# A change to a kernel

A Trainium2 kernel in raw Bass. Each change is traced through the code before it is run; then its result is given, and at the end why.

## The inputs

From the reference program:

~~~python
D_MODEL = 1024
BATCH = 1
SEQ = 256
DEPTH = 1
N_META = 16
BLOCK = 128
PREFIX = BLOCK
N_PAD = PREFIX - N_META
ATT_HEADS = 16
ATT_KV_HEADS = 2
ATT_GROUP = ATT_HEADS // ATT_KV_HEADS
ATT_HEAD_DIM = 64
WINDOW = 128
RET_HEADS = 4
RET_KEY_DIM = 128
RET_VALUE_DIM = 256
ATT_Q_W = ATT_HEADS * ATT_HEAD_DIM
ATT_KV_W = ATT_KV_HEADS * ATT_HEAD_DIM
RET_QK_W = RET_HEADS * RET_KEY_DIM
RET_V_W = RET_HEADS * RET_VALUE_DIM
GATE_W = 2 * D_MODEL
SPLIT_POINTS = (ATT_Q_W,
                ATT_Q_W + ATT_KV_W,
                ATT_Q_W + 2 * ATT_KV_W,
                ATT_Q_W + 2 * ATT_KV_W + RET_QK_W,
                ATT_Q_W + 2 * ATT_KV_W + 2 * RET_QK_W,
                ATT_Q_W + 2 * ATT_KV_W + 2 * RET_QK_W + RET_V_W,
                ATT_Q_W + 2 * ATT_KV_W + 2 * RET_QK_W + 2 * RET_V_W)
IN_WIDTH = ATT_Q_W + 2 * ATT_KV_W + 2 * RET_QK_W + 2 * RET_V_W + GATE_W
N_EXPERTS = 32
TOP_K = 4
D_FF = 1024
SWIGLU_ALPHA = 1.702
SWIGLU_LIMIT = 7.0
EPS = 1e-5
def setup_inputs(seed: int = 0) -> dict:
    key = jax.random.key(seed)
    ks = jax.random.split(key, 20)
    f32 = jnp.float32
    nrm = lambda k, s, sc: jax.random.normal(k, s, f32) * sc
    return {
        "x": nrm(ks[0], (BATCH, SEQ, D_MODEL), 1.0),
        "meta_tokens": nrm(ks[1], (N_META, D_MODEL), 1.0),
        "mix_norm_gain": 1.0 + nrm(ks[2], (DEPTH, D_MODEL), 0.02),
        "w_in": nrm(ks[3], (DEPTH, D_MODEL, IN_WIDTH), D_MODEL ** -0.5),
        "q_norm_gain": 1.0 + nrm(ks[4], (DEPTH, ATT_HEAD_DIM), 0.02),
        "k_norm_gain": 1.0 + nrm(ks[5], (DEPTH, ATT_HEAD_DIM), 0.02),
        "attn_sinks": nrm(ks[6], (DEPTH, ATT_HEADS), 0.5),
        "w_attn_branch": nrm(ks[7], (DEPTH, ATT_Q_W, D_MODEL), ATT_Q_W ** -0.5),
        "w_ret_branch": nrm(ks[8], (DEPTH, RET_V_W, D_MODEL), RET_V_W ** -0.5),
        "w_out": nrm(ks[9], (DEPTH, D_MODEL, D_MODEL), D_MODEL ** -0.5),
        "ffn_norm_gain": 1.0 + nrm(ks[10], (DEPTH, D_MODEL), 0.02),
        "w_router": nrm(ks[11], (DEPTH, D_MODEL, N_EXPERTS), D_MODEL ** -0.5),
        "b_router": nrm(ks[12], (DEPTH, N_EXPERTS), 0.01),
        "w_gate_up": nrm(ks[13], (DEPTH, N_EXPERTS, D_MODEL, 2 * D_FF), D_MODEL ** -0.5),
        "b_gate_up": nrm(ks[14], (DEPTH, N_EXPERTS, 2 * D_FF), 0.01),
        "w_down": nrm(ks[15], (DEPTH, N_EXPERTS, D_FF, D_MODEL), D_FF ** -0.5),
        "b_down": nrm(ks[16], (DEPTH, N_EXPERTS, D_MODEL), 0.01),
    }
def setup_inputs(seed=0):
    import zlib
    import numpy as np
    out = dict(_drawn_inputs(seed))
    spreads = {}
    factors = {'q_norm_gain': 6.981,
     'k_norm_gain': 4.021,
     'b_router': 3.115,
     'b_gate_up': 8.0,
     'b_down': 8.0}
    for name, (base, spread) in spreads.items():
        noise = np.random.default_rng([zlib.crc32(name.encode()), seed]).standard_normal(out[name].shape)
        drawn = base * np.exp(spread * noise) if base else spread * noise
        out[name] = __import__('jax').numpy.asarray(drawn.astype(out[name].dtype))
    for name, factor in factors.items():
        out[name] = (out[name] * factor).astype(out[name].dtype)
    return out
~~~

## The kernel

This version passes the check below. Parts that the changes do not touch are left out, as marked.

~~~python
from contextlib import ExitStack
import numpy as np
import concourse.bass as bass
from concourse import mybir
F32 = mybir.dt.float32
I32 = mybir.dt.int32
U32 = mybir.dt.uint32
ALU = mybir.AluOpType
ACT = mybir.ActivationFunctionType
AX = mybir.AxisListType
P = 128
D = 1024
KC = D // P
META, TOK = 16, 256
ALL = META + TOK
BLK = 128
HEADS, DH = 16, 64
PAIRS = HEADS // 2
RH, RDK, RDV = 4, 128, 256
EXPERTS, TOPK, FF = 32, 4, 1024
EPS = 1e-5
ALPHA, LIMIT = 1.702, 7.0
SLOTS = 12
DOUBLES, SPARES = SLOTS // 2, 3
UCOL = 256
CAP = 64
B1K, B2K = META + BLK, META + 2 * BLK
SCW = B1K + B2K
MASKED = -1.0e30
UNITS = (["kv"] + ["q"] * 4 + ["rq"] * 2 + ["rk"] * 2 + ["rg"] * 4 + ["ga"] * 2 + ["rv"] * 4
         + ["wa"] * 2 + ["ga", "wa"] * 2 + ["gr", "wr"] * 4 + ["out"] * 4)
NU = len(UNITS)
def chunk_table():
    seen, table = {}, []
    for u in UNITS:
        for half in range(2):
            kind = ("k", "v")[half] if u == "kv" else u
            n = seen.get(kind, 0)
            table.append((kind, n))
            seen[kind] = n + 1
    return table
CHUNKS = chunk_table()
AT = {c: i for i, c in enumerate(CHUNKS)}
CONST_COLS = {}
def _const_layout():
    at = 0
    for name, n in (("ones", P), ("ident", P), ("heads2", P), ("halves", 2), ("eps", 1), ("eps64", 1), ("slopes", 2 * HEADS), ("fold", EXPERTS),
                    ("tri", P), ("iota", TOK), ("alibi", SCW), ("decay", RH * TOK), ("decay_meta", RH * TOK)):
        CONST_COLS[name] = (at, n)
        at += n
    return at
N_CONST = _const_layout()
N_CONST_EARLY = CONST_COLS["tri"][0]
PARAM_COLS = {}
def _param_layout():
    at = 0
    for name, n in (("mix_gain", KC), ("ffn_gain", KC), ("q_gain", 1), ("k_gain", 1), ("sinks", HEADS),
                    ("b_router", EXPERTS), ("w_router", KC * EXPERTS), ("b_gate_up", EXPERTS * 16)):
        PARAM_COLS[name] = (at, n)
        at += n
    return at
N_PARAM = _param_layout()
def constants():
    t = np.zeros((P, N_CONST), np.float64)
    def put(name, a):
        at, n = CONST_COLS[name]
        t[:a.shape[0], at:at + n] = a.reshape(a.shape[0], n)
    p = np.arange(P)
    put("ones", np.ones((P, P)))
    put("ident", np.eye(P))
    put("heads2", (p[:, None] // DH == p[None, :] // DH) * 1.0)
    put("halves", (p[:, None] // DH == np.arange(2)[None]) * 1.0)
    put("eps", np.full((P, 1), EPS))
    put("eps64", np.full((P, 1), DH * EPS))
    slope = 2.0 ** (-8.0 * np.arange(1, HEADS + 1) / HEADS)
    by_pair = np.stack([slope[:PAIRS], slope[PAIRS:]], 1)
# ... lines 77 to 80 left out
    near = np.where(p[:, None] >= p[None, :], -(p[:, None] - p[None, :]), MASKED)
    far = np.where(p[None, :] > p[:, None], -(BLK + p[:, None] - p[None, :]), MASKED)
    m = np.arange(META)[None]
    put("alibi", np.concatenate([-(META + p[:, None] - m), near, -(META + BLK + p[:, None] - m), far, near], 1))
    gamma = 1.0 - 2.0 ** (-5.0 - np.arange(RH))
    q = np.arange(TOK)
# ... lines 87 to 92 left out
def build(nc, xT, mix_w, consts, params, b_down, w_gate_up, w_down, out):
    with ExitStack() as ctx:
        def sem(name):
            return ctx.enter_context(nc.semaphore(name))
        ring = ctx.enter_context(nc.sbuf_tensor("ring", [P, SLOTS, 2048], F32))
        arena_bytes = 113280
        arena = ctx.enter_context(nc.sbuf_tensor("arena", [P, arena_bytes // 4], F32))
        cursor = [0]
        def region(cols):
            at = cursor[0]
            cursor[0] += cols
            assert cursor[0] * 4 <= arena_bytes, (cursor[0] * 4, arena_bytes)
            return arena[:, at:at + cols]
        def cut(reg, at, shape, parts=P):
            n = int(np.prod(shape))
            v = reg[0:parts, at:at + n]
            if len(shape) == 2:
                return v.rearrange("p (a b) -> p a b", b=shape[1])
            if len(shape) == 3:
                return v.rearrange("p (a b c) -> p a b c", b=shape[1], c=shape[2])
            return v
# ... lines 114 to 124 left out
        e_sig, e_act = (cut(r_rg, 1024 * i, (8, 2 * CAP)) for i in range(2))
        r_gate = region(4 * TOK)
        gate_sb, e_out = cut(r_gate, 0, (4, TOK)), cut(r_gate, 0, (D,))
        xeT_1 = cut(r_gate, 0, (KC, 2 * CAP))
        r_rq = region(RH * TOK + RH * ALL)
        rqT, rkT = cut(r_rq, 0, (RH, TOK)), cut(r_rq, RH * TOK, (RH, ALL))
        xeT = cut(r_rq, 0, (KC, 2 * CAP))
        rt = 1024
        logits, chosen, wgt, posm = (cut(r_rq, rt + 64 * i, (2, EXPERTS)) for i in range(4))
        top8 = cut(r_rq, rt + 256, (2, 8))
        top8i = cut(r_rq, rt + 272, (2, 8)).bitcast(U32)
        top8f = cut(r_rq, rt + 288, (2, 8))
        neg_top, wsum, wrec = (cut(r_rq, rt + 304 + 2 * i, (2,)) for i in range(3))
        n_max, n_over, n_tmp = (cut(r_rq, rt + 310 + i, (1,)) for i in range(3))
        over_i = cut(r_rq, rt + 314, (1,)).bitcast(I32)
        count = cut(r_rq, rt + 316, (EXPERTS,))
        root_tok, r_tok = (cut(r_rq, rt + 348 + 2 * i, (2,)) for i in range(2))
        wgtT = cut(r_rq, rt + 352, (TOK,), EXPERTS)
        r_rv = region(3 * D)
        k_two = cut(r_rv, 0, (ALL,))
        v_kv = cut(r_rv, 2 * ALL, (2, P))
        v_meta = cut(r_rv, 2 * ALL + 2 * P, (P,), META)
        rv_tok, rv_meta = cut(r_rv, 0, (2, D)), cut(r_rv, 2 * D, (D,), META)
        hsq = cut(r_rv, 0, (KC, TOK))
        part_sq, part_logit = (cut(r_rv, KC * TOK + i * TOK, (TOK,)) for i in range(2))
        gu_raw = cut(r_rv, 0, (16, P))
        r_p = region(2 * 2 * SCW + 4 * BLK + 6 * BLK)
        end_p = cursor[0]
        prob = cut(r_p, 0, (2, 2, SCW))
        probT_meta = cut(r_p, 4 * SCW, (4, BLK), META)
        probT = cut(r_p, 4 * SCW + 4 * BLK, (6, BLK))
        sel, selw, selwT = cut(r_p, 0, (2, 2 * CAP)), cut(r_p, 256, (2, 2 * CAP)), cut(r_p, 512, (TOK,))
        rs, rs_meta = cut(r_p, 0, (RH, 3 * BLK)), cut(r_p, RH * 3 * BLK, (RH, TOK), META)
        r_tmp = region(4 * 2 * TOK)
        tmp, sq = (cut(r_tmp, 1024 * i, (2, 2 * TOK)) for i in range(2))
        r_mix = region(ALL)
        root = region(ALL)
        par = region(N_PARAM)
        b_dn = cut(region(D), 0, (D,), EXPERTS)
        at_con = cursor[0]
        con = region(N_CONST)
        r_u = region(KC * ALL)
        u_sb, u2T = cut(r_u, 0, (KC, ALL)), cut(r_u, 0, (KC, TOK))
        small = region(96)
        q_norm, q_rho, q_slope = (cut(small, 32 * i, (2, PAIRS, 2)) for i in range(3))
        v_tok = region(2)
        hit = r_gate[:, 0:2 * TOPK * EXPERTS].rearrange("p (t r e) -> p t r e", t=2, r=TOPK)
        soft = region(40)
        s_max, s_neg, s_sink, s_esink, s_sum, s_den, s_rec = (cut(soft, 4 * i, (2, 2)) for i in range(7))
        def const(name, parts=P):
            at, n = CONST_COLS[name]
            return con[0:parts, at:at + n]
# ... lines 177 to 179 left out
        def param(name):
            at, n = PARAM_COLS[name]
            return par[:, at:at + n]
        ones, ident = const("ones"), const("ident")
        decay = const("decay").rearrange("p (h q) -> p h q", h=RH)
        decay_meta = const("decay_meta", META).rearrange("p (h q) -> p h q", h=RH)
        sinks = param("sinks").rearrange("p (j x) -> p j x", x=2)
        w_rt = param("w_router").rearrange("p (k e) -> p k e", k=KC)
        b_gu = param("b_gate_up").rearrange("p (e c) -> p e c", e=EXPERTS)
        b_gu_quarter = param("b_gate_up").rearrange("p (e c a) -> p a (e c)", e=EXPERTS, a=4)
        slopes = const("slopes").rearrange("p (b j x) -> p b j x", b=2, x=2)
        ps = ctx.enter_context(nc.psum_tensor("ps", [P, 8, 512], F32))
        PROJ, SCORE, PT_META, PT, PV = 0, 2, 4, 5, 7
        COUNT, WT, LOGIT, BIAS = 2, 3, 3, 1
        GATE, UP, DOWN, ADD, Y = 0, 2, 4, 6, 4
        folded, folded_sq = ps[:, COUNT, TOK:TOK + 2 * EXPERTS], ps[:, PROJ, 0:2]
        add_ps = ps[:, ADD:ADD + 2, :].rearrange("p b (c t) -> p b c t", t=TOK)
        landed = [sem(f"landed{i}") for i in range(SLOTS)]
        spare_landed = [sem(f"spare_landed{i}") for i in range(SPARES)]
        pair_landed = [sem(f"pair_landed{i}") for i in range(DOUBLES)]
        tail_landed = [sem(f"tail_landed{i}") for i in range(4)]
        x_in = [sem("x_in0"), sem("x_in1")]
        early_in, params_in, late_in, bdown_in = sem("early_in"), sem("params_in"), sem("late_in"), sem("bdown_in")
        gained = sem("gained")
        squared = sem("squared")
        mix_stat = sem("mix_stat")
        mix_root = sem("mix_root")
        mix_r = sem("mix_r")
        proj_done, proj_read = sem("proj_done"), sem("proj_read")
        k_sq, k_stat, k_root = sem("k_sq"), sem("k_stat"), sem("k_root")
        k_ready, v_turned, v_ready = sem("k_ready"), sem("v_turned"), sem("v_ready")
        q_sq, q_stat, q_root, q_ready = sem("q_sq"), sem("q_stat"), sem("q_root"), sem("q_ready")
        scored, score_read, biased = sem("scored"), sem("score_read"), sem("biased")
        exped, prob_ready = sem("exped"), sem("prob_ready")
        turned, turn_read, att_done, att_read = sem("turned"), sem("turn_read"), sem("att_done"), sem("att_read")
        sig_done = sem("sig_done")
        rv_turned, rv_read = sem("rv_turned"), sem("rv_read")
        rscored, rscore_read = sem("rscored"), sem("rscore_read")
        ret_done, ret_sq, ret_stat, ret_root, ret_ready = (sem("ret_done"), sem("ret_sq"), sem("ret_stat"),
                                                          sem("ret_root"), sem("ret_ready"))
        gate_sig = sem("gate_sig")
        h_sq, h_root, h_r, u2_ready = sem("h_sq"), sem("h_root"), sem("h_r"), sem("u2_ready")
        u2_turned, u2tok_ready = sem("u2_turned"), sem("u2tok_ready")
        parts_read, h_folded, logit_folded = sem("parts_read"), sem("h_folded"), sem("logit_folded")
        logit_done, top_ready, route_exp = sem("logit_done"), sem("top_ready"), sem("route_exp")
        chosen_ready, counted, pairs_ready = sem("chosen_ready"), sem("counted"), sem("pairs_ready")
# ... lines 226 to 234 left out
        summed, stored = sem("summed"), sem("stored")
        vec_step = sem("vec_step")
        def double(d):
            return ring[:, 2 * d:2 * d + 2].rearrange("p a b -> p (a b)")
        homes = ((double(1), pair_landed[1]), (double(2), pair_landed[2]), (double(3), pair_landed[3]),
                 (spare[0], spare_landed[0]), (double(4), pair_landed[4]), (double(5), pair_landed[5]),
                 (double(0), pair_landed[0]), (spare[2], spare_landed[2]))
        def first_place(j):
            if j == 4:
                return spare[1], spare_landed[1], 16
            dst, arrived = homes[j if j < 4 else j - 1]
            return dst, arrived, 16
        def place(m, q, odd=None):
            if isinstance(m, int):
                turn_no = 12 * m + q + 7
                dst, arrived = homes[turn_no % 8]
                return dst, arrived, 16 * (turn_no // 8 + 1)
            turn_no = 12 * odd + q + 7
            dst, arrived = homes[turn_no % 8]
            return dst, arrived, 24 * (m - odd) + 16 * (turn_no // 8 + 1)
        block = ctx.enter_context(nc.Block())
        @block.sync
        def _(sp):
            for h in range(2):
                sp.dma_start(x_sb[:, 4 * h:4 * h + 4], xT[:, 4 * h:4 * h + 4]).then_inc(x_in[h], 16)
            for u in range(NU):
                if u >= SLOTS:
                    sp.wait_ge(proj_done, 2 * (u - SLOTS + 1))
                sp.dma_start(ring[:, u % SLOTS], mix_w[u]).then_inc(landed[u % SLOTS], 16)
            def gate_up_source(lap, q):
                i, x = divmod(q, 2)
                return w_gate_up[bass.ds(2 * lap + x, 1), :, :].rearrange("o (i p j) n -> (o p) i (j n)", i=4, j=2)[:, i]
            def down_source(lap, q):
                g, x = divmod(q, 2)
                return w_down[bass.ds(2 * lap + x, 1), :, :].rearrange("o (g p j) n -> (o p) g (j n)", g=2, j=4)[:, g]
            def both_experts_source(lap, j):
                i, jj = divmod(j, 2)
                return w_gate_up[2 * lap:2 * lap + 2].rearrange("o (i p j) n -> p i j o n", i=4, j=2)[:, i, jj]
            def slot_free(m, q):
                if q >= 8:
                    sp.wait_ge(gu_used, 8 * m + q + 1)
                elif q < 4:
                    sp.wait_ge(gu_used, 8 * m + q + 5)
                else:
                    sp.wait_ge(dn_used, 4 * m + q - 7)
            def first_units():
                for j in range(8):
                    if j < 3:
                        sp.wait_ge(proj_done, 2 * (27 + 2 * j + 1))
                    elif j < 5:
                        sp.wait_ge(proj_read, AT[("wr", KC - 1)] + 1)
                    else:
                        sp.wait_ge(proj_done, 2 * min(NU, 33 + 2 * (j - 5) + 1))
                    dst, arrived, _ = first_place(j)
                    sp.dma_start(dst.rearrange("p (o n) -> p o n", o=2), both_experts_source(0, j)).then_inc(arrived, 16)
            def second_units():
                for q in range(12):
# ... lines 292 to 295 left out
                    elif q < 8:
                        sp.wait_ge(gu_used, q + 1)
                    else:
                        slot_free(0, q)
                    dst, arrived, _ = place(0, q)
                    if q < 2:
                        sp.dma_start(dst.rearrange("p (o n) -> p o n", o=2), both_experts_source(1, q)).then_inc(arrived, 16)
                    else:
                        src = gate_up_source(1, q) if q < 8 else down_source(0, q - 8)
                        sp.dma_start(dst, src).then_inc(arrived, 16)
            def pair_units(m, odd, lap, lap_before):
                for q in range(12):
                    dst, arrived, _ = place(m, q, odd)
                    slot_free(m, q)
                    src = gate_up_source(lap, q) if q < 8 else down_source(lap_before, q - 8)
                    sp.dma_start(dst, src).then_inc(arrived, 16)
            def last_units(m):
                for q in range(2):
                    dst, arrived, _ = place(m, q, 1)
                    slot_free(m, q)
                    sp.dma_start(dst, down_source(15, q)).then_inc(arrived, 16)
                for h in range(2):
                    for q in (2, 3):
                        if h == 0:
                            slot_free(m, q)
                        dst, _, _ = place(m, q, 1)
                        part = slice(2048 * h, 2048 * (h + 1))
                        sp.dma_start(dst[:, part], down_source(15, q)[:, part]).then_inc(tail_landed[2 * h + q - 2], 16)
            first_units()
# ... lines 325 to 340 left out
            sp.wait_ge(stored, 64)
        @block.tensor
        def _(pe):
            mm, turn = nc.tensor.matmul, nc.tensor.transpose
            def project(c):
                kind, i = CHUNKS[c]
# ... lines 347 to 358 left out
                for k in range(KC):
# ... lines 360 to 365 left out
                    elif kind in ("k", "v", "rk", "rv"):
                        rhs = u_sb[:, k]
                    else:
                        rhs = u_sb[:, k, META:ALL]
                    last = mm(ps[:, PROJ + half, 0:rhs.shape[-1]], w[:, k, half * P:(half + 1) * P], rhs,
                              start=(k == 0), stop=(k == KC - 1))
                last.then_inc(proj_done, 1)
            def mix_stats():
                for k in range(KC):
                    if k % 4 == 0:
                        pe.wait_ge(squared, k // 4 + 1)
                    last = mm(ps[:, SCORE, 0:ALL], ones, xsq[:, k], start=(k == 0), stop=(k == KC - 1))
                last.then_inc(mix_stat, 1)
            def mix_stats_by_token():
                for b in range(2):
                    for k in range(KC):
                        last = mm(ps[:, PV, 32 + b:33 + b], xsq[:, k, META + b * BLK:META + (b + 1) * BLK],
                                  ones[:, 0:1], start=(k == 0), stop=(k == KC - 1))
                last.then_inc(mix_stat, 1)
            def q_stats(j):
                pe.wait_ge(q_sq, j + 1)
                if j == 0:
                    pe.wait_ge(mix_root, 2)
                for b in range(2):
                    at = b * HEADS + 2 * j
                    last = mm(ps[:, PV, at:at + 2], sq[:, j % 2, b * BLK:(b + 1) * BLK], const("halves"),
                              start=True, stop=True)
                last.then_inc(q_stat, 1)
            def scores(j):
                if j == 0:
                    pe.wait_ge(q_ready, 1)
                    pe.wait_ge(k_ready, 1)
                else:
                    pe.wait_ge(score_read, j)
                heads = (slice(0, DH), slice(DH, P))
                for x, f in enumerate(heads):
                    mm(ps[:, SCORE + x, 0:B1K], qT[f, j, 0:BLK], k_two[f, 0:B1K], start=True, stop=True)
                for x, f in enumerate(heads):
                    last = mm(ps[:, SCORE + x, B1K:SCW], qT[f, j, BLK:TOK], k_two[f, :], start=True, stop=True)
                last.then_inc(scored, 1)
            def turn_probs(j):
                pe.wait_ge(prob_ready, j + 1)
                if j >= 1:
                    pe.wait_ge(turn_read, j)
                for x in range(2):
                    p_x = prob[:, j % 2, x]
                    for b, at in ((0, 0), (1, B1K)):
                        turn(ps[0:META, PT_META, (2 * b + x) * BLK:(2 * b + x + 1) * BLK], p_x[:, at:at + META], ident)
                    for c, at in enumerate((META, B1K + META, B1K + META + BLK)):
                        last = turn(ps[:, PT + x, c * BLK:(c + 1) * BLK], p_x[:, at:at + BLK], ident)
                last.then_inc(turned, 1)
            def attend(j):
                if j == 0:
                    pe.wait_ge(v_ready, 1)
                    pe.wait_ge(q_root, 2)
                else:
                    pe.wait_ge(att_read, j)
                pe.wait_ge(turn_read, j + 1)
                for b in range(2):
                    for c in range(-1, b + 1):
                        for x in range(2):
                            f = slice(x * DH, (x + 1) * DH)
                            o = ps[f, PV, b * BLK:(b + 1) * BLK]
                            if c < 0:
                                mm(o, v_meta[:, f], probT_meta[:, 2 * b + x], start=True, stop=False)
                            else:
                                last = mm(o, v_kv[:, c, f], probT[:, 3 * x + b + c], start=False, stop=(c == b))
                last.then_inc(att_done, 1)
            def turn_value(i):
                bank = PT_META + i % 2
                pe.wait_ge(proj_read, AT[("rv", i)] + 1)
                if i >= 2:
                    pe.wait_ge(rv_read, i - 1)
                t = tmp[:, i % 2]
                turn(ps[0:META, bank, 0:P], t[:, 0:META], ident)
                turn(ps[:, bank, P:2 * P], t[:, META:META + BLK], ident)
                turn(ps[:, bank, 2 * P:3 * P], t[:, META + BLK:ALL], ident).then_inc(rv_turned, 1)
            def ret_scores(h):
                if h == 0:
                    pe.wait_ge(score_read, PAIRS)
                else:
                    pe.wait_ge(rscore_read, h)
                q = rqT[:, h]
                mm(ps[:, SCORE, 0:TOK], rkT[:, h, META:META + BLK], q, start=True, stop=True)
                mm(ps[:, SCORE, TOK:TOK + BLK], rkT[:, h, META + BLK:ALL], q[:, BLK:TOK], start=True, stop=True)
                mm(ps[0:META, SCORE + 1, 0:TOK], rkT[:, h, 0:META], q, start=True, stop=True).then_inc(rscored, 1)
            def ret_bank(h):
                return (SCORE, SCORE + 1, PT + 1, PV)[h]
            def retain(h):
                pe.wait_ge(rscore_read, RH)
                pe.wait_ge(rv_read, 2 * RH)
                bank = ret_bank(h)
                for v in range(2):
                    f = slice((2 * h + v) * P, (2 * h + v + 1) * P)
                    o = ps[:, bank, v * TOK:(v + 1) * TOK]
                    mm(o, rv_meta[:, f], rs_meta[:, h], start=True, stop=False, skip_group_check=True)
                    mm(o, rv_tok[:, 0, f], rs[:, h, 0:TOK], start=False, stop=False, skip_group_check=True)
                    last = mm(o[:, BLK:TOK], rv_tok[:, 1, f], rs[:, h, TOK:TOK + BLK], start=False, stop=True,
                              skip_group_check=True)
                last.then_inc(ret_done, 1)
            def ret_stats(h):
                pe.wait_ge(ret_sq, h + 1)
                bank = PT_META + h % 2
                if h >= 2:
                    pe.wait_ge(ret_root, h - 1)
                for v in range(2):
                    last = mm(ps[:, bank, 0:TOK], ones, sq[:, h % 2, v * TOK:(v + 1) * TOK], start=(v == 0), stop=(v == 1))
                last.then_inc(ret_stat, 1)
            pe.wait_ge(early_in, 16)
            mix_stats()
            pe.wait_ge(gained, 2)
            project(0)
            project(1)
            mix_stats_by_token()
            project(2)
            pe.wait_ge(k_sq, 1)
            mm(ps[:, PT + 1, 0:ALL], const("heads2"), sq[:, 0, 0:ALL], start=True, stop=True).then_inc(k_stat, 1)
            pe.wait_ge(proj_read, AT[("v", 0)] + 1)
            turn(ps[0:META, PT_META, 0:P], tmp[:, 1, 0:META], ident)
            turn(ps[:, PT, 0:P], tmp[:, 1, META:META + BLK], ident)
            turn(ps[:, PT, P:2 * P], tmp[:, 1, META + BLK:ALL], ident).then_inc(v_turned, 1)
            for j in range(PAIRS):
                project(AT[("q", j)] + 1)
                q_stats(j)
            for i in range(PAIRS + 1):
                c = AT[("rq", 0)] + 2 * i
                if i > 0:
                    project(c)
                    turn_probs(i - 1)
                if i < PAIRS:
                    scores(i)
                project(c + 1)
                if i > 0:
                    attend(i - 1)
            project(AT[("ga", 2)])
            project(AT[("ga", 3)])
            for h in range(RH):
                project(AT[("rv", 2 * h)])
                if h > 0:
                    turn_value(2 * h - 1)
                ret_scores(h)
# ... lines 507 to 525 left out
            def route(g):
                pe.wait_ge(u2_ready, 4 * g + 4)
                for i in range(4):
                    mm(ps[EXPERTS * i:EXPERTS * (i + 1), LOGIT, 0:TOK], w_rt[:, 4 * g + i], u2T[:, 4 * g + i],
                       start=(g == 0), stop=(g == 1), skip_group_check=True)
                pe.wait_ge(h_sq, 4 * g + 4)
                for i in range(4):
                    last = mm(ps[EXPERTS * i:EXPERTS * (i + 1), LOGIT, TOK:2 * TOK], ones[:, 0:EXPERTS], hsq[:, 4 * g + i],
                              start=False, stop=(g == 1), skip_group_check=True)
                return last
            for k in range(KC):
# ... lines 537 to 540 left out
            for t in range(2):
                for k in range(KC):
                    last = turn(ps[:, Y + 2 * t + k // 4, (k % 4) * P:(k % 4 + 1) * P], u2T[:, k, t * P:(t + 1) * P], ident)
                last.then_inc(u2_turned, 1)
            fold = const("fold")
            pe.wait_ge(parts_read, 1)
            for t in range(2):
                last = mm(folded_sq[:, t:t + 1], part_sq[:, t * P:(t + 1) * P], fold[:, 0:1],
                          start=True, stop=True)
            last.then_inc(h_folded, 1)
            pe.wait_ge(parts_read, 2)
            for t in range(2):
                last = mm(folded[:, t * EXPERTS:(t + 1) * EXPERTS], part_logit[:, t * P:(t + 1) * P], fold,
                          start=True, stop=True)
            last.then_inc(logit_folded, 1)
            for a in range(4):
                for j in range(4):
                    last = mm(ps[EXPERTS * a:EXPERTS * (a + 1), BIAS, j * P:(j + 1) * P],
                              ident.rearrange("p (i j) -> p j i", j=4)[:, j], b_gu_quarter[:, a], start=True, stop=True)
            last.then_inc(bias_turned, 1)
            pe.wait_ge(chosen_ready, 1)
            mm(ps[:, COUNT, 0:EXPERTS], const("tri"), chosen[:, 0], start=True, stop=True)
            mm(ps[:, COUNT, EXPERTS:2 * EXPERTS], ones, chosen[:, 0], start=True, stop=False)
            mm(ps[:, COUNT, EXPERTS:2 * EXPERTS], const("tri"), chosen[:, 1], start=False, stop=True)
            mm(ps[:, COUNT, 2 * EXPERTS:3 * EXPERTS], ones, chosen[:, 0], start=True, stop=False)
            mm(ps[:, COUNT, 2 * EXPERTS:3 * EXPERTS], ones, chosen[:, 1], start=False, stop=True).then_inc(counted, 1)
            def gather(bank):
                for k in range(KC):
                    o = ps[:, bank + k // 4, (k % 4) * P:(k % 4 + 1) * P]
                    for t in range(2):
                        last = mm(o, u2tok[:, t, k * P:(k + 1) * P], sel[:, t], start=(t == 0), stop=(t == 1))
                last.then_inc(gathered, 1)
            halves = (slice(0, CAP), slice(CAP, 2 * CAP))
            def landed_unit(where):
                dst, arrived, value = where
                pe.wait_ge(arrived, value)
                return dst
            def gate_up_both(j, home, columns):
                w = landed_unit(home)
                for b in range(4):
                    for x, half in enumerate(halves):
                        at = x * 2048 + b * 512
                        last = mm(ps[half, GATE + b], columns[:, j, half], w[:, at:at + 512], start=(j == 0), stop=(j == 7))
                last.then_inc(gu_used, 1)
            def gate_up(i, where, columns):
                w = [landed_unit(where(2 * i + x)) for x in range(2)]
                for jj in range(2):
                    j = 2 * i + jj
                    for b in range(4):
                        at = jj * 2048 + b * 512
                        for x, half in enumerate(halves):
                            last = mm(ps[half, GATE + b], columns[:, j, half], w[x][:, at:at + 512],
                                      start=(j == 0), stop=(j == 7))
                            if jj == 1 and b == 3:
                                last.then_inc(gu_used, 1)
            def turn_hidden(n, bank):
                pe.wait_ge(raw_copied, 2 * n + 2)
                for c in range(16):
                    last = turn(ps[:, bank + c // 4, (c % 4) * P:(c % 4 + 1) * P], gu_raw[:, c], ident)
                last.then_inc(gu_turned, 1)
            def turn_weighted(m):
                pe.wait_ge(selw_ready, m + 1)
                pe.wait_ge(added, 4 * m + 3)
                for t in range(2):
                    last = turn(ps[:, ADD, t * P:(t + 1) * P], selw[:, t], ident)
                last.then_inc(selw_turned, 1)
            def down_step(w, g, j, b, x):
                k = 4 * g + j
                return mm(ps[halves[x], DOWN + b], e_act[:, k, halves[x]], w[:, j * D + b * 512:j * D + (b + 1) * 512],
                          start=(k == 0), stop=(k == 7))
            def down(g, w):
                for b in range(2):
                    for j in range(4):
                        for x in range(2):
                            last = down_step(w[x], g, j, b, x)
                            if b == 1 and j == 3:
                                last.then_inc(dn_used, 1)
                    if g == 1 and b == 0:
                        last.then_inc(first_half, 1)
            def add_back(groups, weights, columns):
                for b in range(4):
                    if not (isinstance(groups, int) and groups + b < 2):
                        pe.wait_ge(added, groups + b - 1)
                    for c in range(2):
                        at = (2 * b + c) * P
                        last = mm(add_ps[:, b % 2, c], weights[:, at:at + P], columns, start=True, stop=True)
                    last.then_inc(summed, 1)
            def first_pair():
                pe.wait_ge(xe_ready, 1)
                for j in range(7):
                    gate_up_both(j, first_place(j), xeT)
                pe.wait_ge(sel_ready, 2)
                gather(DOWN)
                gate_up_both(7, first_place(7), xeT)
                pe.wait_ge(xe_ready, 2)
                turn_hidden(0, DOWN)
            def second_gate_up():
                for j in range(2):
                    gate_up_both(j, place(0, j), xeT_1)
                for i in range(1, 4):
                    gate_up(i, lambda q: place(0, q), xeT_1)
                pe.wait_ge(up_biased, 1)
                pe.wait_ge(bdown_in, 16)
                add_back(0, b_dn, wgtT)
            def pair(m, odd=None, last_pair=False):
                if not (isinstance(m, int) and m == 0):
                    pe.wait_ge(xe_ready, m + 2)
# ... lines 648 to 665 left out
            for t in range(2):
                last = turn(ps[0:EXPERTS, WT, t * P:(t + 1) * P], wgt[:, t], ident)
            last.then_inc(wgt_turned, 1)
            pe.wait_ge(u2tok_ready, 2)
# ... lines 670 to 680 left out
            with pe.Fori(2, last_m, 2) as m:
                pair(m, 0)
                pair(m + 1, 1)
            pair(last_m, 0, True)
            pe.wait_ge(act_ready, last_m + 2)
            pe.wait_ge(eout_ready, 2 * last_m + 2)
# ... lines 687 to 700 left out
            for b in range(4):
                pe.wait_ge(eout_ready, 2 * last_m + 3 + b // 2)
                pe.wait_ge(added, 4 * last_m + 7 + b)
                for c in range(2):
                    at = (2 * b + c) * P
                    last = mm(add_ps[:, b % 2, c], e_out[:, at:at + P], selwT, start=True, stop=True)
                last.then_inc(summed, 1)
        @block.scalar
        def _(act):
            A = nc.scalar.activation
# ... lines 711 to 718 left out
            act.wait_ge(mix_stat, 1)
            A(root, ps[:, SCORE, 0:ALL], ACT.Sqrt, bias=const("eps"), scale=1.0 / D).then_inc(mix_root, 1)
            act.wait_ge(params_in, 16)
            act.wait_ge(proj_read, 1)
            A(sq[:, 0, 0:ALL], tmp[:, 0, 0:ALL], ACT.Square).then_inc(k_sq, 1)
            def query(j):
                c = AT[("q", j)]
                act.wait_ge(proj_done, c + 1)
                if j >= 2:
                    act.wait_ge(q_stat, j - 1)
                if j == 0:
                    act.wait_ge(k_stat, 1)
                A(sq[:, j % 2, 0:TOK], ps[:, PROJ + c % 2, 0:TOK], ACT.Square).then_inc(q_sq, 1)
                act.wait_ge(proj_read, c)
                A(qT[:, j], ps[:, PROJ + c % 2, 0:TOK], ACT.Copy, scale=param("q_gain")).then_inc(proj_read, 1)
            act.wait_ge(mix_stat, 2)
            A(v_tok, ps[:, PV, 32:34], ACT.Copy, scale=1.0 / D).then_inc(mix_root, 1)
            query(0)
            act.wait_ge(mix_r, 1)
            A(root, ps[:, PT + 1, 0:ALL], ACT.Sqrt, bias=const("eps"), scale=1.0 / DH).then_inc(k_root, 1)
            act.wait_ge(v_turned, 1)
            A(v_meta, ps[0:META, PT_META, 0:P], ACT.Copy)
            A(v_kv, ps[:, PT, 0:2 * P].rearrange("p (c f) -> p c f", c=2), ACT.Copy).then_inc(v_ready, 1)
            for j in range(1, PAIRS):
                query(j)
            act.wait_ge(q_stat, PAIRS)
            act.wait_ge(mix_r, 2)
            for b in range(2):
                A(q_norm[:, b], ps[:, PV, b * HEADS:(b + 1) * HEADS].rearrange("p (j x) -> p j x", x=2), ACT.Sqrt,
                  bias=v_tok[:, b:b + 1]).then_inc(q_root, 1)
            for i in range(PAIRS + 1):
                if i > 0:
                    j = i - 1
                    act.wait_ge(turned, j + 1)
                    if j >= 1:
                        act.wait_ge(att_done, j)
                    A(probT_meta, ps[0:META, PT_META].rearrange("p (a b) -> p a b", b=BLK), ACT.Copy)
                    A(probT.rearrange("p (x c) q -> p x (c q)", x=2), ps[:, PT:PT + 2, 0:3 * BLK],
                      ACT.Copy).then_inc(turn_read, 1)
                if i < PAIRS:
                    act.wait_ge(biased, i + 1)
                    for x in range(2):
                        for b, (lo, hi) in enumerate(((0, B1K), (B1K, SCW))):
                            v = prob[:, i % 2, x, lo:hi]
                            A(v, v, ACT.Exp, bias=s_neg[:, b, x:x + 1], scale=q_rho[:, b, i, x:x + 1],
                              accum_out=s_sum[:, b, x:x + 1])
                    A(s_esink, s_sink, ACT.Exp).then_inc(exped, 1)
                if i > 0:
                    act.wait_ge(att_done, i)
                    A(attT[:, i - 1], ps[:, PV, 0:TOK], ACT.Copy).then_inc(att_read, 1)
            act.wait_ge(proj_read, AT[("ga", 3)] + 1)
            for h in range(RH):
                A(sig_rg[:, 2 * h:2 * h + 2], rgT[:, 2 * h:2 * h + 2], ACT.Sigmoid).then_inc(sig_done, 1)
            A(gate_sb, gate_sb, ACT.Sigmoid).then_inc(gate_sig, 4)
            def value_read(i):
                act.wait_ge(rv_turned, i + 1)
                bank = PT_META + i % 2
                f = slice(i * P, (i + 1) * P)
                A(rv_meta[:, f], ps[0:META, bank, 0:P], ACT.Copy)
                A(rv_tok[:, :, f], ps[:, bank, P:3 * P].rearrange("p (c f) -> p c f", c=2), ACT.Copy).then_inc(rv_read, 1)
            for i in range(2 * RH):
                value_read(i)
            def ret_bank(h):
                return (SCORE, SCORE + 1, PT + 1, PV)[h]
            def ret_square(h):
                act.wait_ge(ret_done, h + 1)
                if h >= 2:
                    act.wait_ge(ret_stat, h - 1)
                A(sq[:, h % 2], ps[:, ret_bank(h)], ACT.Square).then_inc(ret_sq, 1)
            def ret_sqrt(h):
                act.wait_ge(ret_stat, h + 1)
                if h >= 1:
                    act.wait_ge(ret_ready, h)
                A(root[:, 0:TOK], ps[:, PT_META + h % 2, 0:TOK], ACT.Sqrt, bias=const("eps"),
                  scale=1.0 / RDV).then_inc(ret_root, 1)
            ret_square(0)
# ... lines 795 to 801 left out
            for kind in ("ga", "gr"):
                for i in range(4 if kind == "ga" else 0, KC):
                    act.wait_ge(proj_read, AT[(kind, i)] + 1)
                    A(gate_sb[:, i % 4], gate_sb[:, i % 4], ACT.Sigmoid).then_inc(gate_sig, 1)
# ... lines 806 to 808 left out
            act.wait_ge(logit_done, 1)
            A(part_sq, ps[:, LOGIT, TOK:2 * TOK], ACT.Copy).then_inc(parts_read, 1)
            act.wait_ge(parts_read, 1)
            A(part_logit, ps[:, LOGIT, 0:TOK], ACT.Copy).then_inc(parts_read, 1)
            act.wait_ge(h_folded, 1)
            A(root_tok, folded_sq, ACT.Sqrt, bias=const("eps"),
# ... lines 815 to 819 left out
            for t in range(2):
                act.wait_ge(u2_turned, t + 1)
                A(u2tok[:, t].rearrange("p (i j f) -> p i j f", i=4, j=2),
                  ps[:, Y + 2 * t:Y + 2 * t + 2].rearrange("p b f -> p (b f)").rearrange("p (i f j) -> p i j f", i=4, j=2), ACT.Copy,
                  scale=r_tok[:, t:t + 1]).then_inc(u2tok_ready, 1)
            act.wait_ge(bias_turned, 1)
            A(b_gu.rearrange("p e (c j) -> p e c j", j=4), ps[:, BIAS].rearrange("p (j e c) -> p e c j", j=4, c=4),
              ACT.Copy).then_inc(bias_ready, 1)
            act.wait_ge(wgt_turned, 1)
            A(wgtT, ps[0:EXPERTS, WT, 0:TOK], ACT.Copy).then_inc(wgtT_ready, 1)
            def raw_gate(n):
                act.wait_ge(gu_used, 8 * n + 8)
                A(gu_raw[:, 0:8].rearrange("p (g j) f -> p g j f", g=2),
                  ps[:, GATE:GATE + 2].rearrange("p g (f j) -> p g j f", j=4), ACT.Copy).then_inc(raw_copied, 1)
            def gate_sigmoid(n):
                act.wait_ge(gate_ready, n + 1)
                A(e_sig, e_gate, ACT.Sigmoid, scale=ALPHA).then_inc(sig_ready, 1)
            def down_read(m):
                act.wait_ge(first_half, m + 1)
                A(e_out[:, 0:512], ps[:, DOWN], ACT.Copy).then_inc(eout_ready, 1)
                act.wait_ge(dn_used, 4 * m + 4)
                A(e_out[:, 512:D], ps[:, DOWN + 1], ACT.Copy).then_inc(eout_ready, 1)
            def weights_read(m):
                act.wait_ge(selw_turned, m + 1)
                A(selwT, ps[:, ADD, 0:TOK], ACT.Copy).then_inc(selwT_ready, 1)
            act.wait_ge(pairs_ready, 1)
            over = act.value_load(over_i[0:1, :], min_val=0, max_val=48)
# ... lines 847 to 855 left out
            down_read(last_m + 1)
        @block.vector
        def _(dve):
            V = nc.vector
            steps = [0]
            def link(ins):
                steps[0] += 1
                ins.then_inc(vec_step, 1)
                dve.wait_ge(vec_step, steps[0])
# ... lines 865 to 873 left out
            def evict(c, dst):
                n = dst.shape[-1]
                dve.wait_ge(proj_done, c + 1)
                V.tensor_tensor(dst, ps[:, PROJ + c % 2, 0:n], r_mix[:, ALL - n:ALL], ALU.mult).then_inc(proj_read, 1)
# ... lines 878 to 881 left out
            link(V.reciprocal(root, root))
            V.scalar_tensor_tensor(k_two, tmp[:, 0, 0:ALL], param("k_gain"), root, ALU.mult, ALU.mult).then_inc(k_ready, 1)
            dve.wait_ge(mix_root, 2)
            V.tensor_scalar(v_tok, v_tok, EPS, DH * EPS, ALU.add, ALU.mult).then_inc(mix_r, 1)
            dve.wait_ge(q_root, 2)
            V.reciprocal(q_rho, q_norm).then_inc(q_ready, 1)
            dve.wait_ge(late_in, 16)
            link(V.tensor_tensor(q_slope, q_norm, slopes, ALU.mult))
            def place_of(c):
                kind, i = CHUNKS[c]
                return {"rq": rqT, "rk": rkT, "rg": rgT, "ga": gate_sb}[kind][:, i]
# ... lines 893 to 910 left out
            def normalise(i):
                dve.wait_ge(exped, i + 1)
                link(V.tensor_tensor(s_den, s_sum, s_esink, ALU.add))
                link(V.reciprocal(s_rec, s_den))
                for x in range(2):
                    for b, (lo, hi) in enumerate(((0, B1K), (B1K, SCW))):
                        v = prob[:, i % 2, x, lo:hi]
                        last = V.tensor_scalar(v, v, s_rec[:, b, x:x + 1], None, ALU.mult)
                last.then_inc(prob_ready, 1)
# ... lines 920 to 947 left out
            def ret_out(h):
                bank = (SCORE, SCORE + 1, PT + 1, PV)[h]
                dve.wait_ge(ret_root, h + 1)
                rr = tmp[:, 0, 0:TOK]
                link(V.reciprocal(rr, root[:, 0:TOK]))
                g = rgT[:, 2 * h:2 * h + 2]
                link(V.tensor_tensor(g, g, rr.rearrange("p (o t) -> p o t", o=1).to_broadcast([P, 2, TOK]), ALU.mult))
                V.tensor_tensor(g, g, ps[:, bank].rearrange("p (v t) -> p v t", v=2), ALU.mult).then_inc(ret_ready, 1)
# ... lines 956 to 1018 left out
            def select(lap, rnd):
                place = posm[:, :, bass.ds(2 * lap, 2)]
                col = const("iota")[:, bass.ds(CAP * rnd, CAP)]
                V.tensor_tensor(sel.rearrange("p t (x s) -> p t x s", x=2),
                                col.rearrange("p (a b s) -> p a b s", a=1, b=1).to_broadcast([P, 2, 2, CAP]),
                                place.rearrange("p t (x o) -> p t x o", o=1).to_broadcast([P, 2, 2, CAP]),
                                ALU.is_equal).then_inc(sel_ready, 1)
            def weigh(m, lap, rnd):
                place = posm[:, :, bass.ds(2 * lap, 2)]
                col = const("iota")[:, bass.ds(CAP * rnd, CAP)]
                w = wgt[:, :, bass.ds(2 * lap, 2)]
                over = selw.rearrange("p t (x s) -> p t x s", x=2)
                V.tensor_tensor(over, col.rearrange("p (a b s) -> p a b s", a=1, b=1).to_broadcast([P, 2, 2, CAP]),
                                place.rearrange("p t (x o) -> p t x o", o=1).to_broadcast([P, 2, 2, CAP]),
                                ALU.is_equal).then_inc(selw_placed, 1)
                dve.wait_ge(selw_placed, m + 1)
                V.tensor_tensor(over, over, w.rearrange("p t (x o) -> p t x o", o=1).to_broadcast([P, 2, 2, CAP]),
                                ALU.mult).then_inc(selw_ready, 1)
            def columns_read(n, columns, bank):
                dve.wait_ge(gathered, n + 1)
                V.tensor_copy(columns.rearrange("p (b c) s -> p b (c s)", b=2), ps[:, bank:bank + 2]).then_inc(xe_ready, 1)
            def hidden(n, lap, turned=GATE):
                def link(ins, k):
                    ins.then_inc(vec_step, 1)
                    dve.wait_ge(vec_step, 2 * n + step0 + k)
                def biased(out, bank, half, sem_read, sem_value):
                    for b in range(2):
                        at = 8 * half + 4 * b
                        bias = b_gu[:, bass.ds(2 * lap, 2), at:at + 4].rearrange("p x (k s) -> p k x s", s=1)
                        last = V.tensor_tensor(out[:, 4 * b:4 * b + 4].rearrange("p k (x s) -> p k x s", x=2),
                                               ps[:, bank + b].rearrange("p (k x s) -> p k x s", k=4, x=2),
                                               bias.to_broadcast([P, 4, 2, CAP]), ALU.add)
                    last.then_inc(sem_read, 1)
                    dve.wait_ge(sem_read, sem_value)
# ... lines 1053 to 1065 left out
            def add_up(groups):
                for b in range(4):
                    dve.wait_ge(summed, groups + b + 1)
                    h = x_sb[:, 2 * b:2 * b + 2, META:ALL]
                    V.tensor_tensor(h, h, add_ps[:, b % 2], ALU.add).then_inc(added, 1)
            def pair(m, last_pair):
                weigh(m, m & 15, (m >> 4) & 3)
                if not last_pair:
                    select((m + 2) & 15, ((m + 2) >> 4) & 3)
                hidden(m + 1, (m + 1) & 15)
                if not last_pair:
                    columns_read(m + 2, xeT, GATE)
                add_up(4 * m + 4)
# ... lines 1079 to 1113 left out
    def columns(kind, i):
        if kind == "q":
            return np.concatenate([i * DH + a, (i + PAIRS) * DH + a])
        return base[kind] + i * P + np.arange(P)
    return columns
def kernel(**inputs):
# ... lines 1120 to 1134 left out
    def by_feature(v):
        return v.reshape(KC, P).T
    params = np.concatenate([
        by_feature(a["mix_norm_gain"][0]), by_feature(a["ffn_norm_gain"][0]),
        np.tile(a["q_norm_gain"][0], 2)[:, None], np.tile(a["k_norm_gain"][0], 2)[:, None],
# ... lines 1140 to 1149 left out
    args = [nc.dram_tensor(f"in_{k}", v.shape, F32, kind="ExternalInput").ap() for k, v in arrays.items()]
    out = nc.dram_tensor("out", (P, KC, TOK), F32, kind="ExternalOutput").ap()
# ... lines 1152 to 1156 left out
~~~

## The check

Each version is built for the chip and then run in the instruction-level simulator with its race detector on. The run must end, and the outputs must be finite and agree with the reference within bounds. A version can fail by a data race, a semaphore race, a deadlock, NaN or inf, wrong values, a read of memory that it has not written, or a refusal by the build. The simulator fills memory that was never written with NaN and refuses most reads of bytes that still belong to an earlier tile.

## Change 1, to the kernel above

~~~diff
--- before.py
+++ after.py
@@ -24,6 +24,7 @@
 DOUBLES, SPARES = SLOTS // 2, 3
 UCOL = 256
 CAP = 64
+QUARTER = 32
 B1K, B2K = META + BLK, META + 2 * BLK
 SCW = B1K + B2K
 MASKED = -1.0e30
@@ -143,7 +144,7 @@
         r_rv = region(3 * D)
         k_two = cut(r_rv, 0, (ALL,))
         v_kv = cut(r_rv, 2 * ALL, (2, P))
-        v_meta = cut(r_rv, 2 * ALL + 2 * P, (P,), META)
+        v_meta = cut(r_rv, 2 * ALL + 2 * P, (P,), 2 * QUARTER)
         rv_tok, rv_meta = cut(r_rv, 0, (2, D)), cut(r_rv, 2 * D, (D,), META)
         hsq = cut(r_rv, 0, (KC, TOK))
         part_sq, part_logit = (cut(r_rv, KC * TOK + i * TOK, (TOK,)) for i in range(2))
@@ -151,7 +152,7 @@
         r_p = region(2 * 2 * SCW + 4 * BLK + 6 * BLK)
         end_p = cursor[0]
         prob = cut(r_p, 0, (2, 2, SCW))
-        probT_meta = cut(r_p, 4 * SCW, (4, BLK), META)
+        probT_meta = cut(r_p, 4 * SCW, (TOK,), 2 * QUARTER)
         probT = cut(r_p, 4 * SCW + 4 * BLK, (6, BLK))
         sel, selw, selwT = cut(r_p, 0, (2, 2 * CAP)), cut(r_p, 256, (2, 2 * CAP)), cut(r_p, 512, (TOK,))
         rs, rs_meta = cut(r_p, 0, (RH, 3 * BLK)), cut(r_p, RH * 3 * BLK, (RH, TOK), META)
@@ -201,6 +202,7 @@
         x_in = [sem("x_in0"), sem("x_in1")]
         early_in, params_in, late_in, bdown_in = sem("early_in"), sem("params_in"), sem("late_in"), sem("bdown_in")
         gained = sem("gained")
+        zeros_set = sem("zeros_set")
         squared = sem("squared")
         mix_stat = sem("mix_stat")
         mix_root = sem("mix_root")
@@ -253,6 +255,9 @@
             dst, arrived = homes[turn_no % 8]
             return dst, arrived, 24 * (m - odd) + 16 * (turn_no // 8 + 1)
         block = ctx.enter_context(nc.Block())
+        @block.gpsimd
+        def _(pool):
+            nc.gpsimd.memset(v_meta, 0.0).then_inc(zeros_set, 1)
         @block.sync
         def _(sp):
             for h in range(2):
@@ -407,10 +412,13 @@
                 pe.wait_ge(prob_ready, j + 1)
                 if j >= 1:
                     pe.wait_ge(turn_read, j)
+                both = prob[:, j % 2].rearrange("p x c -> p (x c)")
+                for b, at in ((0, 0), (1, B1K)):
+                    o = ps[0:2 * QUARTER, PT_META, b * BLK:(b + 1) * BLK]
+                    turn(o, both[:, SCW + at - QUARTER:SCW + at + QUARTER], ident)
+                    turn(o[0:QUARTER], both[:, at:at + QUARTER], ident)
                 for x in range(2):
                     p_x = prob[:, j % 2, x]
-                    for b, at in ((0, 0), (1, B1K)):
-                        turn(ps[0:META, PT_META, (2 * b + x) * BLK:(2 * b + x + 1) * BLK], p_x[:, at:at + META], ident)
                     for c, at in enumerate((META, B1K + META, B1K + META + BLK)):
                         last = turn(ps[:, PT + x, c * BLK:(c + 1) * BLK], p_x[:, at:at + BLK], ident)
                 last.then_inc(turned, 1)
@@ -421,15 +429,14 @@
                 else:
                     pe.wait_ge(att_read, j)
                 pe.wait_ge(turn_read, j + 1)
-                for b in range(2):
-                    for c in range(-1, b + 1):
-                        for x in range(2):
-                            f = slice(x * DH, (x + 1) * DH)
-                            o = ps[f, PV, b * BLK:(b + 1) * BLK]
-                            if c < 0:
-                                mm(o, v_meta[:, f], probT_meta[:, 2 * b + x], start=True, stop=False)
-                            else:
-                                last = mm(o, v_kv[:, c, f], probT[:, 3 * x + b + c], start=False, stop=(c == b))
+                mm(ps[:, PV, 0:TOK], v_meta, probT_meta, start=True, stop=False, skip_group_check=True)
+                heads = (slice(0, DH), slice(DH, P))
+                for x, f in enumerate(heads):
+                    mm(ps[f, PV, 0:TOK], v_kv[:, 0, f], probT[:, 3 * x:3 * x + 2], start=False, stop=False,
+                       skip_group_check=True)
+                for x, f in enumerate(heads):
+                    last = mm(ps[f, PV, BLK:TOK], v_kv[:, 1, f], probT[:, 3 * x + 2], start=False, stop=True,
+                              skip_group_check=True)
                 last.then_inc(att_done, 1)
             def turn_value(i):
                 bank = PT_META + i % 2
@@ -482,6 +489,7 @@
             mm(ps[:, PT + 1, 0:ALL], const("heads2"), sq[:, 0, 0:ALL], start=True, stop=True).then_inc(k_stat, 1)
             pe.wait_ge(proj_read, AT[("v", 0)] + 1)
             turn(ps[0:META, PT_META, 0:P], tmp[:, 1, 0:META], ident)
+            mm(ps[QUARTER:QUARTER + META, PT_META, 0:P], tmp[:, 1, 0:META], ident, start=True, stop=True)
             turn(ps[:, PT, 0:P], tmp[:, 1, META:META + BLK], ident)
             turn(ps[:, PT, P:2 * P], tmp[:, 1, META + BLK:ALL], ident).then_inc(v_turned, 1)
             for j in range(PAIRS):
@@ -737,7 +745,9 @@
             act.wait_ge(mix_r, 1)
             A(root, ps[:, PT + 1, 0:ALL], ACT.Sqrt, bias=const("eps"), scale=1.0 / DH).then_inc(k_root, 1)
             act.wait_ge(v_turned, 1)
-            A(v_meta, ps[0:META, PT_META, 0:P], ACT.Copy)
+            act.wait_ge(zeros_set, 1)
+            A(v_meta[0:META, 0:DH], ps[0:META, PT_META, 0:DH], ACT.Copy)
+            A(v_meta[QUARTER:QUARTER + META, DH:P], ps[QUARTER:QUARTER + META, PT_META, DH:P], ACT.Copy)
             A(v_kv, ps[:, PT, 0:2 * P].rearrange("p (c f) -> p c f", c=2), ACT.Copy).then_inc(v_ready, 1)
             for j in range(1, PAIRS):
                 query(j)
@@ -752,7 +762,7 @@
                     act.wait_ge(turned, j + 1)
                     if j >= 1:
                         act.wait_ge(att_done, j)
-                    A(probT_meta, ps[0:META, PT_META].rearrange("p (a b) -> p a b", b=BLK), ACT.Copy)
+                    A(probT_meta, ps[0:2 * QUARTER, PT_META, 0:TOK], ACT.Copy)
                     A(probT.rearrange("p (x c) q -> p x (c q)", x=2), ps[:, PT:PT + 2, 0:3 * BLK],
                       ACT.Copy).then_inc(turn_read, 1)
                 if i < PAIRS:
~~~

### Trace

1. The hunks in order:
 - `QUARTER = 32` is a new constant.
 - `v_meta` becomes 64 partitions × 128 columns in `r_rv`, at columns 800..927.
 - `probT_meta` becomes 64 partitions × 256 columns in `r_p`, at columns 1664..1919.
 - `zeros_set` is a new semaphore.
 - A gpsimd block memsets `v_meta`.
 - `turn_probs` writes PT_META (bank 4) on partitions 0..63, columns 0..255, with four transposes of 64 and 32 columns.
 - `attend` uses one start matmul over PV (bank 7), then four accumulating ones.
 - A matmul by `ident` writes bank 4, partitions 32..47.
 - ScalarE fills two blocks of `v_meta` after `zeros_set`.
 - ScalarE copies 64 × 256 into `probT_meta`.

2. Does the taller `v_meta` overlap live data? `r_rv` holds `k_two` at 0..271 and `v_kv` at 544..799; `v_meta` begins at 2*272+256 = 800. `rv_tok`, `hsq`, `part_*` and `gu_raw` share these columns, but they belong to later phases. `value_read(0)` is the first `rv_tok` write. It follows `act.wait_ge(att_done, i)` with i = 8 in ScalarE's own stream, so the last PE read of `v_meta` has finished by then.

3. The memset waits on nothing, so could it destroy early data such as `xsq`? The left-out layout lines 114 to 124 come before `r_rv = region(3 * D)`, and `region` hands out successive columns. No printed cut of `r_rv` carries startup data. `k_two` is written only after `k_root`, at other columns. The memset meets no early user on the printed lines.

4. Order of the memset against the ScalarE writes: `nc.gpsimd.memset(v_meta, 0.0).then_inc(zeros_set, 1)` is matched by `act.wait_ge(zeros_set, 1)`. One increment and one waiter make the semaphore unambiguous. PE reads `v_meta` only after `pe.wait_ge(v_ready, 1)`, and that increment sits on the third ScalarE copy. The Trainium skill's PSUM page calls the ScalarE queue strict FIFO, and the two `v_meta` copies precede the signalling one on it. GpSimd writes SBUF only, which is legal.

5. Contents of `v_meta`. `turn(ps[0:META, PT_META, 0:P], ...)` gives V meta transposed on partitions 0..15. The new matmul has lhsT `tmp[:, 1, 0:META]` [128,16] and rhs `ident` [128,128], so the same 16 rows land on 32..47. Start partition 32 is a column-tile position. The `turn` increments `v_turned` after both. ScalarE then writes [0:16, 0:64] and [32:48, 64:128]; everything else in the 64 × 128 stays zero. Both PSUM reads touch written bytes only.

6. `turn_probs`, j = 0: `both` is 832 columns, with SCW = 144 + 272 = 416.
 - For b = 0, at = 0: columns 384..447. Partitions 0..31 get head 0's columns 384..415, and 32..63 get head 1's columns 0..31. The second transpose replaces partitions 0..31 with head 0's columns 0..31.
 - For b = 1, at = 144: columns 528..591. Partitions 32..63 get head 1's columns 144..175, then 0..31 get head 0's columns 144..175.
 Meta keys are columns 0..15 and 144..159, so they land on partitions 0..15 and 32..47. j = 3 and j = 7 use the other half of `prob` (index 1) with the same numbers.

7. Is the overwrite of partitions 0..31 safe? Both writers are TensorE instructions on one queue. The PSUM page states that matmuls complete in program order, so the 32-row result is final. Could the second transpose add instead of replace? The existing transposes rewrite the same PT columns for every j, and without replacement the results would already pile up. `turned` is on the last PT transpose, after all of these.

8. Waits around bank 4. For j ≥ 1, `turn_read` j precedes. For j = 0, the last reader is ScalarE's `v_meta` copying, which precedes its exps; `exped` leads through `normalise` to `prob_ready` 1, which PE waits for. After `attend(7)` with `turn_read` 8, `turn_value` may reuse the bank. No unordered bank pair appears. Overwriting `prob` for j + 2 is in the partly omitted `bias_scores`; the new reads still end before `turned`, as the old ones did.

9. `probT_meta` reads `ps[0:64, PT_META, 0:TOK]`. Columns 0..127 (b = 0) and 128..255 (b = 1) on all 64 partitions were written in step 6. The destination ends at column 1920, below `probT` at 1664 + 512 = 2176, and `prob` ends at 1664. ScalarE waits `att_done` j before rewriting, so `attend(j-1)` has read it.

10. Do the extra rows spoil sums? Rows 16..31 and 48..63 carry block-key probabilities, finite after normalisation, and they meet zeros of the memset. Rows 0..15 meet zeros for features 64..127, and rows 32..47 meet zeros for features 0..63. Out[f, q] is therefore exactly the meta term of f's own head. No unwritten NaN is multiplied, since all 64 rows on both sides are written.

11. `attend`'s accumulation. The start matmul (K = 64, M = 128, N = 256) clears bank 7 in all four quadrants and sets columns 0..255. Then `v_kv[:, 0, f]` with `probT[:, 3x:3x+2]` adds: slots 0,1 for x = 0 and 3,4 for x = 1. Old indices `3 * x + b + c` gave 3x for (0,0) and 3x+1 for (1,0), so they agree. `v_kv[:, 1, f]` with slot 3x+2 adds to columns 128..255, the old (1,1). Nothing clears bits midway, since every later flag is `start=False`.

12. Columns 0..127 never receive `stop=True`. On hardware the stop flag has no observable effect, and `retain` in the base kernel has that very shape with `skip_group_check=True`: its last matmul covers only `o[:, BLK:TOK]`. That closes the group question.

13. Is the moving operand `probT[:, 3 * x:3 * x + 2]`, three-dimensional [128,2,128], acceptable against a [64,256] output? It is contiguous, 256 elements each side, and its partitions come from dim 0. The Trainium skill does not say whether the builder wants equal ranks; a small residue remains.

14. Bank 7 conflicts: at j = 0, `q_root` 2 covers ScalarE's reads of the query statistics, and the older `v_tok` read precedes them on ScalarE. For j ≥ 1, `att_read` j covers the previous copy. The two heads' outputs are different column tiles of one bank, which may run together. K = 64 at row 0 followed by K = 128 shares rows, so these are not disjoint row tiles. No removed wait is found; both the waits on `turn_read` and `att_read` stand.

15. Weighing: values, written bytes and ordering all close. The riskiest access is the full 64-row read of `v_meta` against `probT_meta`, closed by the memset together with `act.wait_ge(zeros_set, 1)` and by the 64-column transposes. The remaining doubt is builder acceptance of the three-dimensional moving operand. The forecast is that the version passes.

Verdict before the run: it passes the check (chance of passing: 85 in 100).

### Result

The version passed the check. It also gave the right result on a Trainium2 chip.

## Why change 1 passed

A near version was refused by the build:

~~~text
AssertionError: matmul: the stationary operand (lhsT) lowers to [[28320, 128], [416, 2], [1, 32]], which must be a [K, M] pattern with exactly one free dimension (got 3 dims including the partition dim); slice or rearrange lhsT so its free dims merge (the compiler back end: "RHS AP can only have one free dimension")
  line 1159, in kernel: build(nc, *args, out)
  line 347, in build: @block.tensor
  line 499, in _: turn_probs(i - 1)
  line 416, in turn_probs: turn(ps[0:2 * QUARTER, PT_META, b * BLK:(b + 1) * BLK], prob[:, j % 2, :, at:at + QUARTER], ident)
~~~

From that version to this one:

~~~diff
--- before.py
+++ after.py
@@ -413,6 +413,9 @@
                 if j >= 1:
                     pe.wait_ge(turn_read, j)
+                both = prob[:, j % 2].rearrange("p x c -> p (x c)")
                 for b, at in ((0, 0), (1, B1K)):
-                    turn(ps[0:2 * QUARTER, PT_META, b * BLK:(b + 1) * BLK], prob[:, j % 2, :, at:at + QUARTER], ident)
+                    o = ps[0:2 * QUARTER, PT_META, b * BLK:(b + 1) * BLK]
+                    turn(o, both[:, SCW + at - QUARTER:SCW + at + QUARTER], ident)
+                    turn(o[0:QUARTER], both[:, at:at + QUARTER], ident)
                 for x in range(2):
                     p_x = prob[:, j % 2, x]
~~~

The change must bring two heads' meta columns, 416 apart in `prob`, onto partitions 0..31 and 32..63. The obvious way is one transpose of `prob[:, j % 2, :, at:at + QUARTER]`. The near version did that and the build refused it. The data is the stationary operand there, and it lowers to `[[28320, 128], [416, 2], [1, 32]]`: two free dimensions that cannot merge, because the 32-column runs are 416 apart. The deciding rule, one free dimension for lhsT, comes from the message.

This version flattens the two heads into `both` and takes `both[:, SCW + at - QUARTER:SCW + at + QUARTER]`, 64 consecutive columns: 384..447 for at = 0 and 528..591 for at = 144. The upper 32 are head 1's columns from `at`, so they reach partitions 32..63. The lower 32 are the wrong columns of head 0 or head 1. `turn(o[0:QUARTER], both[:, at:at + QUARTER], ident)` then replaces partitions 0..31 with head 0's columns from `at`; the PSUM page says PSUM writes land in issue order.

Of each 32 rows only 16 are meta keys. The other rows meet zeros from `nc.gpsimd.memset(v_meta, 0.0)`, which ScalarE's fills follow through `act.wait_ge(zeros_set, 1)`.

The trace in hindsight. Step 6 did the main work, with the columns and partitions right, and steps 7 and 10 completed it. No step tested the free dimensions of the stationary operand, the point on which the near version was refused; step 13 doubted only the moving one. Step 2 is false in one place: "`rv_tok`, `hsq`, `part_*` and `gu_raw` share these columns". `part_sq` starts at KC * TOK = 2048, beyond `v_meta` at 800..927; its closure is unaffected. The pass settles step 13's doubt: the build accepts `probT[:, 3 * x:3 * x + 2]` as the moving operand. Step 3 rested partly on the left-out layout lines, and step 8 left the rewriting of `prob` to a `bias_scores` that it calls partly omitted, a name that no printed line shows.

To carry over. When a change gathers strided pieces through a transpose or matmul, lower the stationary operand by hand and check that its free dimensions merge into one; if a wider contiguous slice replaces it, check which write leaves the final rows.
